# A change to a kernel

A Trainium2 kernel in raw Bass. Each change is traced through the code before it is run; then its result is given, and at the end why.

## The inputs

From the reference program:

~~~python
D_MODEL = 1024
BATCH = 1
SEQ = 1024
DEPTH = 1
D_MIX = D_MODEL
D_ATTN = D_MIX // 2
D_POOL = D_MIX - D_ATTN
HEAD_DIM = 64
N_Q_HEADS = D_ATTN // HEAD_DIM
N_KV_HEADS = 2
Q_PER_KV = N_Q_HEADS // N_KV_HEADS
D_KV = N_KV_HEADS * HEAD_DIM
WINDOW = 128
BLOCK = 128
N_BUCKETS = 32
MAX_DISTANCE = 128
POOL_WINDOWS = (2, 4, 8, 16)
N_POOL_GROUPS = len(POOL_WINDOWS)
POOL_GROUP = D_POOL // N_POOL_GROUPS
D_IN = 2 * D_ATTN + 2 * D_KV + 2 * D_POOL
EPS = 1e-6
NEG = -1e30
CHUNK = 64
N_PREV_CHUNKS = 8
BAND_CHUNKS = N_PREV_CHUNKS + 1
N_HEADS = 16
D_ATTN_2 = N_HEADS * HEAD_DIM
D_CONV = D_MODEL
CONV_WIDTH = 3
MAX_REL = 256
D_FF = 4 * D_MODEL
N_BRANCHES = 2
NEG_INF = -1e30
_drawn_inputs = setup_inputs
def setup_inputs(seed=0):
    out = dict(first_inputs(seed))
    for name, value in second_inputs(seed + 1).items():
        if name != "x":
            out[name + "_2"] = value
    return out
def setup_inputs(seed=0):
    import zlib
    import numpy as np
    out = dict(_drawn_inputs(seed))
    spreads = {}
    factors = {'attn_sink': 8.0,
     'q_norm_g_2': 8.0,
     'k_norm_g_2': 8.0,
     'rel_bias_2': 3.345,
     'conv_b_2': 7.381,
     'b_gate_2': 8.0}
    for name, (base, spread) in spreads.items():
        noise = np.random.default_rng([zlib.crc32(name.encode()), seed]).standard_normal(out[name].shape)
        drawn = base * np.exp(spread * noise) if base else spread * noise
        out[name] = __import__('jax').numpy.asarray(drawn.astype(out[name].dtype))
    for name, factor in factors.items():
        out[name] = (out[name] * factor).astype(out[name].dtype)
    return out
~~~

## The kernel

This version passes the check below. Parts that the changes do not touch are left out, as marked.

~~~python
import concourse.bass as bass
from concourse import mybir
from contextlib import ExitStack
import numpy as np
P = 128
T = 1024
NT = T // P
D = 1024
KB = D // P
CW = 256
HD = 64
EPS = 1e-6
# ... lines 13 to 32 left out
def program(nc, io, out):
    ctx = ExitStack()
    with ctx:
        def sb(stack, name, shape, dt=F32):
            return stack.enter_context(nc.sbuf_tensor(name, shape, dt))
        def sem(name):
            return ctx.enter_context(nc.semaphore(name))
# ... lines 40 to 53 left out
        w_raw = sb(ctx, "w_raw", [P, KB, CW])
        w_hi = [sb(ctx, f"w_hi{s}", [P, KB, CW], F32R) for s in range(2)] + [None]
        w_lo = [sb(ctx, f"w_lo{s}", [P, KB, CW], F32R) for s in range(2)] + [None]
# ... lines 57 to 81 left out
        raw_in = sem("raw_in")
        hi_done = sem("hi_done")
        split_done = sem("split_done")
# ... lines 85 to 92 left out
        def load_weights(sp, first, last):
            for s0, s1, w, row0, col0, wide in segs:
# ... lines 95 to 98 left out
                def one(n, c):
                    if not (isinstance(n, int) and n == 0):
                        sp.wait_ge(split_done, n)
                    if wide:
                        h, col = (c % 2, c // 2) if halves else (0, c)
                        sp.dma_start(halved(w_raw), wv[h][:, :, col0 + 512 * col:col0 + 512 * (col + 1)]).then_inc(raw_in, 16)
                    else:
                        sp.dma_start(w_raw[:, :, :], wv[0][:, :, bass.ds(c * CW + col0, CW)]).then_inc(raw_in, 16)
# ... lines 107 to 112 left out
        def pieces(slot, high_ready):
            for k in range(0, KB, 2):
                hi = nc.gpsimd.tensor_tensor(w_hi[slot][:, k:k + 2, :], w_raw[:, k:k + 2, :],
                                             zero[:, 0:1].unsqueeze(2).to_broadcast([P, 2, CW]), ALU.add)
            hi.then_inc(hi_done, 1)
            high_ready()
            for k in range(0, KB, 2):
                lo = nc.gpsimd.tensor_tensor(w_lo[slot][:, k:k + 2, :], w_raw[:, k:k + 2, :],
                                             w_hi[slot][:, k:k + 2, :].bitcast(F32), ALU.subtract)
            lo.then_inc(split_done, 1)
        def split_weights(pool, first, last, start, used, rolled=True):
            def one(n, slot):
# ... lines 125 to 127 left out
                pieces(slot, lambda: pool.wait_ge(hi_done, n + 1))
# ... lines 129 to 161 left out
        def fm_unit(pe, n, slot, fb, u, psl, ready=None, freed=None):
            if fb == 0:
                pe.wait_ge(split_done, n + 1)
            pe.wait_ge(ev_fm, u + 1)
            for k in range(KB):
# ... lines 167 to 169 left out
                last = three_passes(lambda h: ps[:, 2 * psl + h, :], w_hi[slot][:, k, cols], w_lo[slot][:, k, cols],
# ... lines 171 to 175 left out
        def fm_half(n, fb, psl, h):
            slot, cols = slot_of(n), slice(fb * P, (fb + 1) * P)
            for k in range(KB):
                last = three_passes(lambda _: ps[:, 2 * psl + h, :], w_hi[slot][:, k, cols], w_lo[slot][:, k, cols],
# ... lines 180 to 184 left out
        def phase_merge(start):
# ... lines 186 to 191 left out
            with ExitStack() as mem, nc.Block() as block:
# ... lines 193 to 221 left out
                def _(pe):
                    def unit(w, done, ready=None, release=False):
                        n, slot, psl = start + w // 2, slot_of(start + w // 2), (w + 2) % 4
                        if w % 2 == 0:
                            pe.wait_ge(split_done, n + 1)
                        for k in range(KB):
# ... lines 228 to 230 left out
                            last = three_passes(lambda h: ps[:, 2 * psl + h, :], w_hi[slot][:, k, cols], w_lo[slot][:, k, cols],
# ... lines 232 to 246 left out
                    high, low = halved(w_hi[slot_of(W_OUT2)]), halved(w_lo[slot_of(W_OUT2)])
                    pe.wait_ge(split_done, W_OUT2 + 1)
# ... lines 249 to 315 left out
                def _(dve):
# ... lines 317 to 325 left out
                    def low(source, k):
                        dve.wait_ge(n_hi.sem, hi0 + 8 * source + k + 1)
                        nc.vector.tensor_tensor(a_lo[:, k, :], row(source, k), a_hi[:, k, :].bitcast(F32),
                                                ALU.subtract).then_inc(n_lo.sem, 1)
# ... lines 330 to 365 left out
        def tm_unit(t, bank, col, slot, b_hi, b_lo, ks):
            for k in ks:
                last = three_passes(lambda h: ps[:, bank, col:col + CW], b_hi[:, k, t * P:(t + 1) * P],
                                    b_lo[:, k, t * P:(t + 1) * P], lambda h: w_hi[slot][:, k, :],
                                    lambda h: w_lo[slot][:, k, :], (0,), k == 0, k == KB - 1)
            return last
        def wide_unit(t, bank, slot, h):
            high, low = halved(w_hi[slot]), halved(w_lo[slot])
# ... lines 374 to 378 left out
        def wide_first(pe, n, slot, c):
            pe.wait_ge(split_done, n + 1)
# ... lines 381 to 383 left out
        def wide_second(pe, n, slot):
            pe.wait_ge(split_done, n + 1)
# ... lines 386 to 465 left out
        def phase_first():
# ... lines 467 to 500 left out
            with ExitStack() as mem, nc.Block() as block:
# ... lines 502 to 524 left out
                hi_part, lo_part = sem("hi_part_1"), sem("lo_part_1")
# ... lines 526 to 533 left out
                scored, maxed, exped, scaled = sem("scored_1"), sem("maxed_1"), sem("exped_1"), sem("scaled_1")
                turned, pthi, ptlo = sem("turned_1"), sem("pthi_1"), sem("ptlo_1")
                valued, o_half, o_done = sem("valued_1"), sem("o_half_1"), sem("o_done_1")
                def x_ready(eng, t):
                    eng.wait_ge(*row_in[t % 4].at(16 * (t // 4 + 1)))
                def both(t):
                    return ps[:, 2 * (t % 2):2 * (t % 2) + 2, :].rearrange("p b (f n) -> p (b f) n", n=P)
                def pt_bank(n, nk):
                    return ps[:, PT_BANK + n % 2, 0:nk * P].rearrange("p (j n) -> p j n", n=P)
                @block.sync
                def _(sp):
                    def load_x(t):
                        sp.dma_start(res[:, t, :], x_in[t * P:(t + 1) * P, :]).then_inc(row_in[t % 4].sem, 16)
                    def spread(ext, row, h0, h1, width, done):
                        sp.dma_start(ext[h0:h1].rearrange("h p n -> p h n"),
                                     row[h0:h1, :].unsqueeze(0).to_broadcast([P, h1 - h0, width])).then_inc(done, 16)
                    def load_bias(p):
                        if p >= 2:
                            sp.wait_ge(maxed, 16 * (p - 1))
                        for j in range(2):
                            sp.dma_start(bias[:, p % 2, j, LEFT:AFTER],
                                         bass.AP(ext1.tensor, (2 * p + j) * (P * 512) + 127, [[511, P], [1, WIN]])
                                         ).then_inc(bias_in[p % 2], 16)
                    load_x(0)
                    sp.dma_start(g_pre[:, :], io["pre_norm_g"].partition_broadcast(P)).then_inc(gain_in, 16)
                    load_x(1)
                    for part in range(4):
                        sp.dma_start(w_raw[:, 2 * part:2 * part + 2, :],
                                     io["w_in"][part * 2 * P:(part + 1) * 2 * P, 0:CW].rearrange("(k p) n -> p k n", p=P)
                                     ).then_inc(raw_part[part], 16)
                    load_x(2)
                    load_x(3)
                    for t in range(4, NT):
                        x_ready(sp, t - 4)
                        load_x(t)
                    sp.dma_start(sink_t[:, :], io["attn_sink"].partition_broadcast(P)).then_inc(sink_in, 16)
                    load_weights(sp, 1, 2)
                    sp.wait_ge(rows_st, 32)
                    spread(ext1, row1, 0, 2, 512, ext1_st)
                    sp.wait_ge(ext1_st, 16)
                    load_bias(0)
                    spread(ext1, row1, 2, 8, 512, ext1_st)
                    load_weights(sp, 2, 3)
                    sp.wait_ge(ext1_st, 32)
                    load_bias(1)
                    for n in (3, 4, 5, 6, 7, 8):
                        if n < 7:
                            spread(ext2, row2, 4 * (n - 3), 4 * (n - 3) + 4, 768, ext2_st)
                        load_weights(sp, n, n + 1)
                        if n == 4:
                            load_bias(2)
                        if n == 6:
                            load_bias(3)
                @block.gpsimd
                def _(pool):
                    nc.gpsimd.memset(zero[:, :], 0.0).then_inc(made, 1)
                    nc.gpsimd.memset(eps_t[:, :], EPS).then_inc(made, 1)
                    nc.gpsimd.memset(ident[:, :], 0.0).then_inc(made, 1)
                    pool.wait_ge(made, 3)
                    nc.gpsimd.affine_select(out=ident[:, :], in_=ident[:, :], compare_op=ALU.not_equal, fill=1.0,
# ... lines 594 to 607 stand in the diff
                    def turn_x(t):
                        pe.wait_ge(normed, t + 1)
                        if t >= 2:
                            pe.wait_ge(x_lo, t - 1)
                        for f in range(KB):
                            last = nc.tensor.transpose(ps[:, 2 * (t % 2) + f // 4, (f % 4) * P:(f % 4 + 1) * P],
                                                       res[:, t, f * P:(f + 1) * P], ident[:, :])
                        last.then_inc(turned_x, 1)
                    def project_kv(t):
                        pe.wait_ge(x_lo, t + 1)
                        if t >= 2:
                            pe.wait_ge(v_lo, t - 1)
                        for part in range(4):
                            if t == 0 and part < 3:
                                pe.wait_ge(lo_part, part + 1)
                            elif t == 0:
                                pe.wait_ge(split_done, 1)
                            last = tm_unit(t, KV_BANKS[t % 2], 0, 0, a_hi, a_lo, (2 * part, 2 * part + 1))
                        last.then_inc(kv_mm, 1)
                    def turn_k(t):
                        pe.wait_ge(kf_in, t + 1)
                        if t == 4:
                            pe.wait_ge(klo, 1)
                        nc.tensor.transpose(ps[:, KT_BANK, (t % 4) * P:(t % 4 + 1) * P], kf[:, t % 2, :],
                                            ident[:, :]).then_inc(kt, 1)
                    def fill(g0, g1):
                        for g in range(g0, g1):
                            x, k = g // KB, g % KB
                            chunk, fb, kind, index, half = fills[x]
                            if k == 0:
                                pe.wait_ge(split_done, chunk + 1)
                                if x >= 2 and fills[x - 2][2] == "q":
                                    pe.wait_ge(qlo, 2 * fills[x - 2][3] + fills[x - 2][4] + 1)
# ... lines 641 to 645 left out
                            last = three_passes(lambda _: ps[:, G_BANKS[x % 2], :], w_hi[slot][:, k, cols], w_lo[slot][:, k, cols],
# ... lines 647 to 656 left out
                        if n in (0, 6):
                            pe.wait_ge(klo, 1 + n // 6)
                        if n == 0:
                            pe.wait_ge(zeroed, 1)
                        if n >= 2:
                            pe.wait_ge(maxed, n - 1)
                        for kk in (k_hi, k_lo):
                            last = nc.tensor.matmul(ps[:, S_BANK + n % 2, c0:c0 + w], q_st[:, p % 2, j, b * P:(b + 1) * P],
                                                    kk[:, p // 2, k0 * P:k1 * P], start=kk is k_hi, stop=kk is k_lo)
                        last.then_inc(scored, 1)
                    def turn(n):
                        p, b, j = place(n)
                        c0, w = columns(b)
                        pe.wait_ge(scaled, n + 1)
                        if n >= 2:
                            pe.wait_ge(ptlo, n - 1)
                        for i in range(w // P):
                            last = nc.tensor.transpose(ps[:, PT_BANK + n % 2, i * P:(i + 1) * P],
                                                       prob[:, n % 3, c0 + i * P:c0 + (i + 1) * P], ident[:, :])
                        last.then_inc(turned, 1)
                    def values(m):
                        p, b, _ = place(2 * m)
                        k0, k1 = window(b)
                        pe.wait_ge(ptlo, 2 * m + 2)
                        if m >= 2:
                            pe.wait_ge(o_done, m - 1)
                        if m == 1:
                            pe.wait_ge(klo, 2)
                        for i in range(k1 - k0):
                            for pt in (pt_hi, pt_lo):
                                last = nc.tensor.matmul(ps[:, O_BANKS[m % 2], 0:2 * P], v_st[:, k0 + i, p // 2, :],
                                                        pt[:, m % 2, i, :], start=i == 0 and pt is pt_hi,
                                                        stop=i == k1 - k0 - 1 and pt is pt_lo)
                        last.then_inc(valued, 1)
# ... lines 691 to 700 stand in the diff
                        if s == 5:
                            fill(0, KB)
                    for t in range(4, NT - 1):
                        turn_k(t)
                    scores(0)
                    turn_k(NT - 1)
                    for n in range(STEPS + 1):
                        if n + 1 < STEPS:
                            scores(n + 1)
                        g0, g1 = (group_end(n - 1), group_end(n)) if n < STEPS else (0, 0)
                        middle = (g0 + g1) // 2
                        fill(g0, middle)
                        if n % 2 == 0 and n >= 2:
                            values(n // 2 - 1)
                        if n < STEPS:
                            turn(n)
                        fill(middle, g1)
                @block.scalar
                def _(act):
                    act.dma_start(tab2[:, :], io["rel_rev_2"]).then_inc(tab_in, 16)
                    act.dma_start(tab1[:, :], io["rel_bias"]).then_inc(tab_in, 16)
                    act.dma_start(onehot[:, :], io["onehot"]).then_inc(tab_in, 16)
                    act.sem_inc(ev_fm, 4)
                    act.wait_ge(made, 2)
                    nc.scalar.activation(stat[:, NT - 1, 5:6], eps_t[:, :], ACT.Sqrt)
                    def stats(t):
                        x_ready(act, t)
                        nc.scalar.activation(junk, res[:, t, :], ACT.Square, accum_out=stat[:, t, 0:1]).then_inc(squared, 1)
                        act.wait_ge(squared, t + 1)
                        nc.scalar.activation(stat[:, t, 1:2], stat[:, t, 0:1], ACT.Sqrt, scale=1.0 / D,
                                             bias=eps_t[:, :]).then_inc(rooted, 1)
                    def x_high(t):
                        act.wait_ge(turned_x, t + 1)
                        nc.scalar.activation(a_hi[:, :, t * P:(t + 1) * P], both(t), ACT.Copy).then_inc(x_hi, 1)
# ... lines 735 to 748 left out
                                                            ps[kv * HD:(kv + 1) * HD, KT_BANK, :], ACT.Copy)
                        last.then_inc(khi, 1)
                    def fill_out(x):
                        chunk, fb, kind, index, half = fills[x]
                        toks, bank = slice(half * 512, (half + 1) * 512), G_BANKS[x % 2]
                        act.wait_ge(mm_g, x + 1)
                        if kind == "q":
                            if index >= 2:
                                act.wait_ge(scored, 16 * (index - 2) + 8 * (half + 1))
                            for j in range(2):
                                rows = slice(j * HD, (j + 1) * HD)
                                last = nc.scalar.activation(q_st[rows, index % 2, j, toks], ps[rows, bank, :], ACT.Copy, scale=0.125)
                            last.then_inc(qhi, 1)
                        else:
                            row = index + (0 if kind == "a" else 4)
                            nc.scalar.activation(res[:, row, toks], ps[:, bank, :], ACT.Copy).then_inc(g_out, 1)
                    def exps(n):
                        p, b, j = place(n)
                        r0, r1 = reduced(b)
                        act.wait_ge(maxed, n + 1)
                        nc.scalar.activation(prob[:, n % 3, r0:r1], prob[:, n % 3, r0:r1], ACT.Exp, scale=-1.0,
                                             bias=st[:, n % 3, 0:1], accum_out=st[:, n % 3, 1:2]).then_inc(exped, 1)
                    def high(n):
                        p, b, j = place(n)
                        nk = columns(b)[1] // P
                        m = n // 2
                        act.wait_ge(turned, n + 1)
                        if m >= 2:
                            act.wait_ge(valued, m - 1)
                        nc.scalar.activation(pt_hi[:, m % 2, 0:nk, j * P:(j + 1) * P], pt_bank(n, nk), ACT.Copy).then_inc(pthi, 1)
                    def o_low_half(m):
                        act.wait_ge(valued, m + 1)
                        if m >= 2:
                            act.wait_ge(o_done, m - 1)
# ... lines 783 to 793 stand in the diff
                        if t == 2:
# ... lines 795 to 801 stand in the diff
                            k_high(0)
                        if t == 7:
                            fill_out(0)
                    kv_out(NT - 2)
                    kv_out(NT - 1)
                    for n in range(-1, STEPS + 1):
                        if n + 1 < STEPS:
                            exps(n + 1)
                        if n % 2 == 0 and n >= 2:
                            o_low_half(n // 2 - 1)
                        if 0 <= n < STEPS:
                            high(n)
                        if n == 0:
                            k_high(1)
                        for x in range(1, len(fills)):
                            if n == fill_slot(x) + 1:
                                fill_out(x)
                @block.vector
                def _(dve):
                    link = Chain(dve, chain)
                    dve.sem_inc(mm_tm, 16)
                    dve.sem_inc(ev_tm, 24)
                    dve.sem_inc(st_tm[0], 16)
                    dve.sem_inc(st_tm[1], 16)
                    nc.vector.memset(e1[:, :], NEG).then_inc(e_done, 1)
                    nc.vector.memset(e2[:, :], 0.0).then_inc(e_done, 1)
                    def diagonals():
                        dve.wait_ge(tab_in, 48)
                        dve.wait_ge(e_done, 2)
                        nc.vector.tensor_copy(e2[:, 0:383], tab2[:, 0:1].to_broadcast([16, 383])).then_inc(e_done, 1)
                        nc.vector.tensor_copy(e2[:, 383:767], tab2[:, 0:384]).then_inc(e_done, 1)
                        dve.wait_ge(e_mm, 1)
                        nc.vector.tensor_copy(e1[:, 127:384], ps[0:8, G_BANKS[0], 0:257]).then_inc(e_done, 2)
                    def norm(t):
# ... lines 836 to 846 left out
                    def x_low(t):
                        dve.wait_ge(x_hi, t + 1)
                        nc.vector.tensor_tensor(a_lo[:, :, t * P:(t + 1) * P], both(t),
                                                a_hi[:, :, t * P:(t + 1) * P].bitcast(F32), ALU.subtract).then_inc(x_lo, 1)
                    def v_low(t):
                        dve.wait_ge(v_hi, t + 1)
                        nc.vector.tensor_tensor(v_st[:, t, :, HD:P],
                                                ps[:, KV_BANKS[t % 2], P:2 * P].rearrange("p (v d) -> p v d", d=HD),
                                                v_st[:, t, :, 0:HD].bitcast(F32), ALU.subtract).then_inc(v_lo, 1)
                    def k_low(half):
                        dve.wait_ge(khi, half + 1)
                        toks = slice(half * 512, (half + 1) * 512)
                        for kv in range(2):
                            rows = slice(kv * HD, (kv + 1) * HD)
                            for side in range(2):
                                last = nc.vector.tensor_tensor(k_lo[side * HD:(side + 1) * HD, kv, toks], ps[rows, KT_BANK, :],
                                                               k_hi[rows, kv, toks].bitcast(F32), ALU.subtract)
                        last.then_inc(klo, 1)
                    def q_low(x):
# ... lines 866 to 868 left out
                        for j in range(2):
                            rows, other = slice(j * HD, (j + 1) * HD), slice((1 - j) * HD, (2 - j) * HD)
                            last = nc.vector.scalar_tensor_tensor(q_st[other, index % 2, j, toks], ps[rows, bank, :], 0.125,
                                                                  q_st[rows, index % 2, j, toks].bitcast(F32),
                                                                  ALU.mult, ALU.subtract)
# ... lines 874 to 877 left out
                        r0, r1 = reduced(b)
                        if n % 16 == 0:
                            dve.wait_ge(bias_in[p % 2], 32 * (p // 2 + 1))
                            for col in (BEFORE, AFTER):
                                link(nc.vector.tensor_copy(bias[:, p % 2, :, col:col + 1],
                                                           sink_t[:, 2 * p:2 * p + 2].unsqueeze(2)))
                        if n >= 3:
                            dve.wait_ge(turned, n - 2)
                        dve.wait_ge(scored, n + 1)
                        nc.vector.memset(st[:, s, 3:4], 0.0)
                        nc.vector.tensor_tensor_reduce(out=prob[:, s, r0:r1], in0=ps[:, S_BANK + n % 2, r0:r1],
                                                       in1=bias[:, p % 2, j, r0:r1], scale=-1.0, scalar=3.0e38,
                                                       op0=ALU.add, op1=ALU.min, accum_out=st[:, s, 0:1]).then_inc(maxed, 1)
                    def scale(n):
                        p, b, j = place(n)
                        s = n % 3
                        c0, w = columns(b)
                        dve.wait_ge(exped, n + 1)
                        link(nc.vector.reciprocal(st[:, s, 2:3], st[:, s, 1:2]))
                        nc.vector.tensor_scalar(prob[:, s, c0:c0 + w], prob[:, s, c0:c0 + w], st[:, s, 2:3], None,
                                                ALU.mult).then_inc(scaled, 1)
                    def low(n):
                        p, b, j = place(n)
                        nk = columns(b)[1] // P
                        at = (slice(None), n // 2 % 2, slice(0, nk), slice(j * P, (j + 1) * P))
                        dve.wait_ge(pthi, n + 1)
                        nc.vector.tensor_tensor(pt_lo[at], pt_bank(n, nk), pt_hi[at].bitcast(F32), ALU.subtract).then_inc(ptlo, 1)
                    def o_add(m):
                        p, b, _ = place(2 * m)
                        dve.wait_ge(o_half, m + 1)
                        for j in range(2):
                            cols = slice(j * P, (j + 1) * P)
                            last = nc.vector.tensor_tensor(o_all[j * HD:(j + 1) * HD, p, b * P:(b + 1) * P],
# ... lines 911 to 918 stand in the diff
                        if t >= 3:
                            v_low(t - 3)
                    x_low(NT - 1)
                    v_low(NT - 3)
                    k_low(0)
                    dve.wait_ge(x_lo, NT)
                    link(nc.vector.memset(ps[:, S_BANK:S_BANK + 2, BEFORE:LEFT], 0.0))
                    nc.vector.memset(ps[:, S_BANK:S_BANK + 2, AFTER:AFTER + 1], 0.0).then_inc(zeroed, 1)
                    dve.wait_ge(zeroed, 1)
                    q_low(0)
                    v_low(NT - 2)
                    v_low(NT - 1)
                    dve.wait_ge(sink_in, 16)
                    for n in range(-1, STEPS + 1):
                        if n + 1 < STEPS:
                            largest(n + 1)
                            scale(n + 1)
                        if n % 2 == 0 and n >= 2:
                            o_add(n // 2 - 1)
                        if 0 <= n < STEPS:
                            low(n)
                        if n == 0:
                            k_low(1)
                        for x in range(1, len(fills)):
                            if n == fill_slot(x) + 1 and fills[x][2] == "q":
                                q_low(x)
            for r in row_in:
                r.base += 32
        def phase_mix():
            windows = (2, 4, 8, 16)
            order = (3, 2, 1, 0)
            opened = 6
            P_BANK = 6
            with ExitStack() as mem, nc.Block() as block:
# ... lines 953 to 981 left out
                def _(pe):
                    def unit(i):
                        fb, slot = order[i] % 2, slot_of(W_U1 + i // 2)
                        pe.wait_ge(split_done, W_U1 + i // 2 + 1)
                        if i >= 2:
                            pe.wait_ge(u_out, 2 * i - 2)
                        for half in range(2):
                            for k in range(KB):
                                cols, toks = slice(fb * P, (fb + 1) * P), slice(half * 512, (half + 1) * 512)
                                last = three_passes(lambda _: ps[:, 2 * (i % 2) + half, :], w_hi[slot][:, k, cols],
                                                    w_lo[slot][:, k, cols], lambda _: a_hi[:, k, toks],
# ... lines 993 to 1006 left out
                    def out_part(k):
                        high, low = halved(w_hi[slot_of(W_OUT1)]), halved(w_lo[slot_of(W_OUT1)])
                        if k == 0:
                            pe.wait_ge(split_done, W_OUT1 + 1)
# ... lines 1011 to 1075 left out
                def _(dve):
# ... lines 1077 to 1080 left out
                    def low_a(j):
                        dve.wait_ge(hi_a, j + 1)
                        nc.vector.tensor_tensor(a_lo[:, j, :], res[:, j, :], a_hi[:, j, :].bitcast(F32),
                                                ALU.subtract).then_inc(lo_a, 1)
                    def window_mean(i):
# ... lines 1086 to 1101 left out
                        link(nc.vector.tensor_tensor(y[:, 0:8], y[:, 0:8], u[:, i % 2, 8:16], ALU.subtract))
                        link(nc.vector.tensor_tensor(y[:, T - 8:T], y[:, T - 8:T], u[:, i % 2, T:T + 8], ALU.subtract))
                        nc.vector.scalar_tensor_tensor(y[:, 8:T - 8], summed[:, 8:T - 8], 1.0 / w, u[:, i % 2, 16:T],
                                                       ALU.mult, ALU.subtract).then_inc(ydone, 1)
                        dve.wait_ge(ydone, i + 1)
                        dve.sem_inc(u_free, 1)
                    def y_low(i):
# ... lines 1109 to 1111 left out
                        nc.vector.tensor_tensor(y_lo[:, :], y[:, :], y_hi[:, :].bitcast(F32), ALU.subtract).then_inc(yl, 1)
# ... lines 1113 to 1118 left out
                    def low_p(i):
                        dve.wait_ge(hi_p, i + 1)
                        nc.vector.tensor_tensor(a_lo[:, 4 + order[i], :], res[:, 4 + order[i], :],
                                                a_hi[:, 4 + order[i], :].bitcast(F32), ALU.subtract).then_inc(lo_p, 1)
# ... lines 1123 to 1127 left out
                    nc.vector.tensor_tensor(pw_lo[:, :, :], pw[:, :, :], pw_hi[:, :, :].bitcast(F32),
                                            ALU.subtract).then_inc(pw_ok, 1)
# ... lines 1130 to 1148 left out
        def phase_norm(name, out_start, opened, x_src, gain, post_gain, x_dst, next_dst, next_col):
# ... lines 1150 to 1156 left out
            with ExitStack() as mem, nc.Block() as block:
                w_hi[2] = sb(mem, f"w_hi2_{name}", [P, KB, CW], F32R)
                w_lo[2] = sb(mem, f"w_lo2_{name}", [P, KB, CW], F32R)
# ... lines 1160 to 1190 left out
                def _(pool):
                    def split(n):
                        pool.wait_ge(raw_in, (n + 1) * 16)
                        pieces(slot_of(n), lambda: pool.wait_ge(hi_done, n + 1))
# ... lines 1195 to 1210 left out
                def _(pe):
                    def right(t):
                        if t == 0:
                            pe.wait_ge(split_done, O + 4)
# ... lines 1215 to 1233 left out
                    def next_half(t, h):
                        if h == 0:
                            if t == 0:
                                pe.wait_ge(split_done, O + 5)
# ... lines 1238 to 1240 left out
                        elif t == 0:
                            pe.wait_ge(split_done, O + 6)
                        wide_unit(t, t, slot_of(O + 4 + h), h).then_inc(next_b if h else next_a, 1)
                    pe.wait_ge(split_done, O + 1)
# ... lines 1245 to 1249 left out
                    pe.wait_ge(split_done, O + 2)
                    for t in range(NT):
                        wide_unit(t, t, slot_of(O + 1), 1).then_inc(n_mm_l.sem, 1)
                    pe.wait_ge(split_done, O + 3)
# ... lines 1254 to 1268 left out
                    else:
                        pe.wait_ge(split_done, O + 5)
# ... lines 1271 to 1334 left out
                def _(dve):
# ... lines 1336 to 1371 left out
                    def low(t):
                        dve.wait_ge(n_hi.sem, hi0 + t + 1)
                        nc.vector.tensor_tensor(a_lo[:, :, t * P:(t + 1) * P], both(t),
                                                a_hi[:, :, t * P:(t + 1) * P].bitcast(F32), ALU.subtract).then_inc(n_lo.sem, 1)
# ... lines 1376 to 1404 left out
        def phase_attention(pairs, src, q_col, k_col, v_col, back, ext, norm_gains, w_start, dst, ready_first, ready_rest):
# ... lines 1406 to 1413 left out
            with ExitStack() as mem, nc.Block() as block:
# ... lines 1415 to 1468 left out
                def _(pe):
# ... lines 1470 to 1508 left out
                    def product(chunk, x, ks, out_index):
                        fb, half = (x // 2) % 2, x % 2
                        slot = slot_of(w_start + (x + EARLY) // 4)
                        if 0 in ks:
                            if x % 4 == 0:
                                pe.wait_ge(split_done, chunk + 1)
                            pe.wait_ge(ev_h, out_index + 1)
                        for k in ks:
                            cols = slice(fb * P, (fb + 1) * P)
                            last = three_passes(lambda _: ps[:, G_BANK + x % 2, :], w_hi[slot][:, k, cols],
                                                w_lo[slot][:, k, cols],
# ... lines 1520 to 1524 left out
                    def product_part(i, n, h, last):
                        part = 2 * n + h
                        ends = (8 * KB * part // TAIL, 8 * KB * (part + 1) // TAIL) if last else (2 * part, 2 * part + 2)
# ... lines 1528 to 1664 left out
                def _(dve):
# ... lines 1666 to 1676 left out
                    def round_lo(head, slot, r):
                        dve.wait_ge(hi_r, head * 2 + (r + 1))
                        cols = slice(r * 512, (r + 1) * 512)
                        nc.vector.scalar_tensor_tensor(q_st[HD:P, slot, cols], ps[0:HD, T_BANK, :], gains[0:HD, 0:1],
                                                       q_st[0:HD, slot, cols].bitcast(F32), ALU.mult, ALU.subtract)
                        for side in range(2):
                            ins = nc.vector.scalar_tensor_tensor(k_lo[side * HD:(side + 1) * HD, slot, cols],
                                                                 ps[HD:P, T_BANK, :], gains[HD:P, 0:1],
                                                                 k_hi[HD:P, slot, cols].bitcast(F32),
                                                                 ALU.mult, ALU.subtract)
                        ins.then_inc(lo_r, 1)
                    def v_low(head, slot):
                        dve.wait_ge(hi_v, head + 1)
                        nc.vector.tensor_tensor(v_st[:, slot, :, HD:P], v_raw[:, :, :],
                                                v_st[:, slot, :, 0:HD].bitcast(F32), ALU.subtract)
# ... lines 1692 to 1712 left out
                    def body(i, first, last):
                        link = Chain(dve, dve_self, i * PER)
                        for n in range(STEPS + 2 if last else STEPS):
# ... lines 1716 to 1718 left out
                            def low():
                                if n <= STEPS and not (first and n < 1):
                                    m = n - 1
                                    dve.wait_ge(hi_p, i * STEPS + (m + 1))
                                    for sl, cnt, bank, cols in pt_groups(m):
                                        ins = nc.vector.tensor_tensor(pt_lo[:, sl:sl + cnt, cols],
                                                                      ps[:, bank, 0:cnt * P].rearrange("p (j n) -> p j n", n=P),
                                                                      pt_hi[:, sl:sl + cnt, cols].bitcast(F32), ALU.subtract)
# ... lines 1727 to 1756 left out
        combined, w_high, w_ready = sem("mlp_combined"), sem("mlp_w_high"), sem("mlp_w_ready")
# ... lines 1758 to 1762 left out
        def up_raw(p):
            a = raw_b[:, :, :].rearrange("p k (a n) -> p (k a) n", a=2) if p in ("m2", "m4", "m1", "m6") else w_raw[:, :, :]
            return a[:, 0:4, :] if p in ("m3", "m2", "m6") else a[:, 4:8, :]
        def up_sum(eng, p):
            a, b, op = {"m5": ("m5", "m3", ALU.add), "m2": ("m2", "m4", ALU.add), "m1": ("m1", "m3", ALU.add),
                        "m6": ("m6", "m1", ALU.subtract), "m7": ("m7", "m1", ALU.subtract)}[p]
# ... lines 1769 to 1778 left out
        def up_tile(p, fb, last=False):
            high, low = up_operand(p)
            wh, wl = up_quarter(w_hi, p, last), up_quarter(w_lo, p, last)
# ... lines 1782 to 1791 left out
        def load_up(sp, i, c):
            cols = io["w_up_2"][:, i * 512 + c * CW:i * 512 + (c + 1) * CW].rearrange("(k p) n -> p k n", p=P)
            dst = raw_b[:, :, :].rearrange("p k (a n) -> p (k a) n", a=2) if c else w_raw[:, :, :]
            sp.dma_start(dst, cols).then_inc(b_in if c else a_in, 16)
        def phase_norm_last(opened):
            O = W_OUT2
            RING, T_BANK = 4, 4
            with ExitStack() as mem, nc.Block() as block:
                w_hi[2] = sb(mem, "w_hi2_n3", [P, KB, CW], F32R)
                w_lo[2] = sb(mem, "w_lo2_n3", [P, KB, CW], F32R)
# ... lines 1802 to 1821 left out
                def _(sp):
# ... lines 1823 to 1830 left out
                    sp.wait_ge(split_done, O + 4)
# ... lines 1832 to 1838 left out
                def _(pool):
                    def split(n):
                        pool.wait_ge(raw_in, (n + 1) * 16)
                        pieces(slot_of(n), lambda: pool.wait_ge(hi_done, n + 1))
                    def up_split(n, p):
                        for k in range(0, 4, 2):
                            hi = nc.gpsimd.tensor_tensor(up_quarter(w_hi, p)[:, k:k + 2, :], up_raw(p)[:, k:k + 2, :],
                                                         zero[:, 0:1].unsqueeze(2).to_broadcast([P, 2, CW]), ALU.add)
                        hi.then_inc(w_high, 1)
                        pool.wait_ge(w_high, n)
                        for k in range(0, 4, 2):
                            lo = nc.gpsimd.tensor_tensor(up_quarter(w_lo, p)[:, k:k + 2, :], up_raw(p)[:, k:k + 2, :],
                                                         up_quarter(w_hi, p)[:, k:k + 2, :].bitcast(F32), ALU.subtract)
# ... lines 1852 to 1878 left out
                def _(pe):
                    def right(t):
                        if t == 0:
                            pe.wait_ge(split_done, O + 4)
# ... lines 1883 to 1898 left out
                    pe.wait_ge(split_done, O + 1)
# ... lines 1900 to 1904 left out
                    pe.wait_ge(split_done, O + 2)
                    for t in range(NT):
                        wide_unit(t, t, slot_of(O + 1), 1).then_inc(n_mm_l.sem, 1)
                    pe.wait_ge(split_done, O + 3)
# ... lines 1909 to 1959 left out
                def _(dve):
# ... lines 1961 to 1982 left out
                    def low(t):
                        dve.wait_ge(n_hi.sem, hi0 + t + 1)
                        toks = slice(t * P, (t + 1) * P)
                        nc.vector.tensor_tensor(a_lo[:, plain(t), toks], both(t)[:, plain(t), :],
                                                a_hi[:, plain(t), toks].bitcast(F32), ALU.subtract).then_inc(n_lo.sem, 1)
# ... lines 1988 to 1990 left out
                        nc.vector.tensor_tensor(diff[:, t % 2, :, :], turned_row(t, k0), turned_row(t, k1), ALU.subtract).then_inc(u_sum, 1)
                    def diff_low(t):
                        dve.wait_ge(u_hi, t + 1)
                        toks = slice(t * P, (t + 1) * P)
                        nc.vector.tensor_tensor(a_lo[:, summed(t), toks], diff[:, t % 2, :, :],
                                                a_hi[:, summed(t), toks].bitcast(F32), ALU.subtract).then_inc(u_lo, 1)
# ... lines 1997 to 2012 left out
        def phase_mlp():
# ... lines 2014 to 2016 left out
            UP_ADDS = (("m4", C21, ALU.add), ("m5", C11, ALU.subtract), ("m3", C12, ALU.add), ("m3", C22, ALU.add),
# ... lines 2018 to 2022 left out
            PART_SUMS = {"m5": (C21, C11, ALU.add), "m2": (C12, C22, ALU.add), "m1": (C22, C11, ALU.add),
                         "m6": (C12, C22, ALU.subtract), "m7": (C21, C22, ALU.subtract)}
# ... lines 2025 to 2028 left out
            DOWN_ADDS = {"m1": ((0, 0, ALU.add), (1, 1, ALU.add)), "m2": ((1, 0, ALU.add), (1, 1, ALU.subtract)),
                         "m3": ((0, 1, ALU.add), (1, 1, ALU.add)), "m4": ((0, 0, ALU.add), (1, 0, ALU.add)),
                         "m5": ((0, 0, ALU.subtract), (0, 1, ALU.add)), "m6": ((1, 1, ALU.add),), "m7": ((0, 0, ALU.add),)}
            SPLIT_UP = 20
            with ExitStack() as mem, nc.Block() as block:
# ... lines 2034 to 2036 left out
                r0, r1, r2 = (raw_b, raw_more[:, 1, :, :]), (raw_c, raw_more[:, 0, :, :]), (halved(w_raw), raw_more[:, 2, :, :])
# ... lines 2038 to 2048 left out
                def staged(s):
                    if s < 2:
                        return res[:, 2 * s:2 * s + 2, :].rearrange("p a (b n) -> p (a b) n", n=512)
                    return part[:, (s - 2) % 3, :, :]
# ... lines 2053 to 2179 left out
                def _(pool):
                    def up_low(i, p, last):
                        pool.wait_ge(w_high, i * 7 + (UP.index(p) + 1))
                        high, low = up_quarter(w_hi, p, last), up_quarter(w_lo, p, last)
                        for k in range(0, 4, 2):
                            ins = nc.gpsimd.tensor_tensor(low[:, k:k + 2, :], up_raw(p)[:, k:k + 2, :],
                                                          high[:, k:k + 2, :].bitcast(F32), ALU.subtract)
# ... lines 2187 to 2191 left out
                    for s in range(ND):
                        p, g, h = of(s)
                        pool.wait_ge(w_high, NU + s + 1)
                        for k in range(4):
                            ins = nc.gpsimd.tensor_tensor(down_slot(w_lo, s)[:, k, :], raw_of[p][h][:, k, :],
                                                          down_slot(w_hi, s)[:, k, :].bitcast(F32), ALU.subtract)
                        ins.then_inc(w_ready, 1)
                @block.tensor
                def _(pe):
# ... lines 2201 to 2234 left out
                    for s in range(ND):
# ... lines 2236 to 2239 left out
                        wh, wl = down_slot(w_hi, s), down_slot(w_lo, s)
# ... lines 2241 to 2254 left out
                def _(act):
                    def up_high(i, p, last=False):
                        nc.scalar.activation(up_quarter(w_hi, p, last), up_raw(p), ACT.Copy).then_inc(w_high, 1)
# ... lines 2258 to 2273 left out
                    def down_high(s):
# ... lines 2275 to 2281 left out
                        for k in range(0, 4, 2):
                            ins = nc.scalar.activation(down_slot(w_hi, s)[:, k:k + 2, :], raw_of[p][h][:, k:k + 2, :], ACT.Copy)
                        ins.then_inc(w_high, 1)
# ... lines 2285 to 2354 left out
                def _(dve):
                    def operand_low(n, p):
                        for t in range(4):
# ... lines 2358 to 2360 left out
                            nc.vector.tensor_tensor(low[:, :, toks], turned_sum(p, t), high[:, :, toks].bitcast(F32),
                                                    ALU.subtract).then_inc(u_lo, 1)
# ... lines 2363 to 2380 left out
                    def staged_low(s, ks):
                        for k in ks:
                            dve.wait_ge(u_hi, SPLIT_UP + 4 * s + k + 1)
                            nc.vector.tensor_tensor(down_operand(a_lo, s)[:, k, :], staged(s)[:, k, :],
                                                    down_operand(a_hi, s)[:, k, :].bitcast(F32), ALU.subtract).then_inc(u_lo, 1)
# ... lines 2386 to 2423 left out
                    def down_total(s):
                        p, g, h = of(s)
                        a, b, op = {"m3": (r0, r1, ALU.subtract), "m1": (r1, r2, ALU.add), "m6": (r0, r1, ALU.add),
                                    "m4": (r0, r2, ALU.subtract), "m7": (r0, r1, ALU.add)}[p]
# ... lines 2428 to 2482 left out
        part = sb(u_mem, "mlp_part", [P, 3, 4, 512])
# ... lines 2484 to 2537 left out
~~~

## The check

Each version is built for the chip and then run in the instruction-level simulator with its race detector on. The run must end, and the outputs must be finite and agree with the reference within bounds. A version can fail by a data race, a semaphore race, a deadlock, NaN or inf, wrong values, a read of memory that it has not written, or a refusal by the build. The simulator fills memory that was never written with NaN and refuses most reads of bytes that still belong to an earlier tile.

## Change 1, to the kernel above

~~~diff
--- before.py
+++ after.py
@@ -594,14 +594,11 @@
                                             base=0, pattern=[[-1, P]], channel_multiplier=1).then_inc(made, 1)
                     pool.wait_ge(made, 4)
                     pool.sem_inc(raw_in, 16)
-                    for part in range(4):
-                        if part < 3:
-                            pool.wait_ge(hi_part, part + 1)
-                        else:
-                            pool.wait_ge(hi_done, 1)
+                    for part in range(3):
+                        pool.wait_ge(hi_part, part + 1)
                         ks = slice(2 * part, 2 * part + 2)
                         nc.gpsimd.tensor_tensor(w_lo[0][:, ks, :], w_raw[:, ks, :], w_hi[0][:, ks, :].bitcast(F32),
-                                                ALU.subtract).then_inc(lo_part if part < 3 else split_done, 1)
+                                                ALU.subtract).then_inc(lo_part, 1)
                     split_weights(pool, 1, 8, 0, used, rolled=False)
                 @block.tensor
                 def _(pe):
@@ -691,10 +688,12 @@
                     pe.wait_ge(tab_in, 48)
                     nc.tensor.matmul(ps[0:8, G_BANKS[0], 0:257], tab1[:, :], onehot[:, :], start=True, stop=True).then_inc(e_mm, 1)
                     pe.wait_ge(made, 4)
-                    for s in range(NT + 1):
+                    turn_x(0)
+                    project_kv(0)
+                    for s in range(1, NT + 1):
                         if s < NT:
                             turn_x(s)
-                        if s >= 1:
+                        if s >= 2:
                             project_kv(s - 1)
                         if 2 <= s <= 5:
                             turn_k(s - 2)
@@ -783,11 +782,15 @@
                         nc.scalar.activation(o_tmp[:, m % 2, :], ps[HD:P, O_BANKS[m % 2], 0:2 * P], ACT.Copy).then_inc(o_half, 1)
                     stats(0)
                     stats(1)
-                    for part in range(4):
+                    def w_high(part):
                         act.wait_ge(raw_part[part], 16)
                         ks = slice(2 * part, 2 * part + 2)
                         nc.scalar.activation(w_hi[0][:, ks, :], w_raw[:, ks, :], ACT.Copy
                                              ).then_inc(hi_part if part < 3 else hi_done, 1)
+                    w_high(0)
+                    x_high(0)
+                    for part in range(1, 4):
+                        w_high(part)
                     for t in range(NT):
                         if t + 2 < NT:
                             stats(t + 2)
@@ -795,7 +798,8 @@
                             act.wait_ge(e_done, 6)
                             act.dma_start(row1, e1[:, :]).then_inc(rows_st, 16)
                             act.dma_start(row2, e2[:, :]).then_inc(rows_st, 16)
-                        x_high(t)
+                        if t:
+                            x_high(t)
                         if t >= 2:
                             kv_out(t - 2)
                         if t == 6:
@@ -911,8 +915,13 @@
                                                            ps[0:HD, O_BANKS[m % 2], cols], o_tmp[:, m % 2, cols], ALU.add)
                         last.then_inc(o_done, 1)
                     for t in range(NT):
+                        if t == 1:
+                            x_low(0)
+                            dve.wait_ge(hi_done, 1)
+                            nc.vector.tensor_tensor(w_lo[0][:, 6:8, :], w_raw[:, 6:8, :], w_hi[0][:, 6:8, :].bitcast(F32),
+                                                    ALU.subtract).then_inc(split_done, 1)
                         norm(t)
-                        if t >= 1:
+                        if t >= 2:
                             x_low(t - 1)
                         if t == 1:
                             diagonals()
~~~

### Trace

1. The diff, hunk by hunk.
 - Pool: its loop for chunk 0 now covers parts 0 to 2 only. Each part writes `w_lo[0]`, reads `w_raw` and `w_hi[0]`, and increments `lo_part`. Its wait on `hi_done` and its increment of `split_done` for chunk 0 are gone.
 - PE: `turn_x(0)` and `project_kv(0)` are peeled off in front of the loop, which now starts at s=1. PSUM banks 0 and 1, `KV_BANKS[0]`; `turned_x`, `kv_mm`.
 - ACT, first hunk: the four high parts become `w_high(part)`, with `x_high(0)` between parts 0 and 1. `w_hi[0]`, `a_hi`, `hi_part`, `hi_done`, `x_hi`.
 - ACT, second hunk: `x_high(t)` is skipped at t=0.
 - DVE: at t=1, before `norm(1)`, it runs `x_low(0)`, waits `hi_done` 1, subtracts into `w_lo[0][:, 6:8, :]` and increments `split_done`. The loop's `x_low(t - 1)` starts at t=2.

2. PE order. Before: turn_x(0), turn_x(1), project_kv(0), turn_x(2), project_kv(1). After: turn_x(0), project_kv(0), turn_x(1), turn_x(2), project_kv(1). At s=1 only `turn_x(1)` runs, and at s=8 only `project_kv(7)`. Every tile is turned and projected once. The `turn_k` line for 2 <= s <= 5 keeps its indices; s=0 matched no other printed branch.

3. Does the peeled start form a cycle? `turn_x(0)` needs `normed` 1, which DVE's `norm(0)` gives at t=0 after ACT's `stats(0)`. ACT then runs `w_high(0)`, which needs `raw_part[0]`, and `x_high(0)`, which needs `turned_x` 1. PE's earlier matmul needs `tab_in` 48, and ACT issues those three DMAs first. DVE's `x_low(0)` needs `x_hi` 1. PE's `project_kv(0)` needs `x_lo` 1, `lo_part` 1 to 3, then `split_done` 1.

4. Continuing that chain: `lo_part` 1 to 3 need `hi_part` 1 to 3, from `w_high(0..2)`. `split_done` 1 needs `hi_done` 1 from `w_high(3)`, whose waits are only on `raw_part`. DVE stands at `hi_done` before `norm(1)`, and ACT needs nothing of `norm(1)` until `x_high(1)`. PE's `turn_x(1)` needs `normed` 2, which follows. No cycle appears; `norm`'s body is left out, but its place behind `stats` is unchanged.

5. Indices of the x path. ACT: `x_high(0)` once, then t=1..7. DVE: `x_low(0)` at t=1, x_low(1) at t=2, x_low(6) at t=7, and `x_low(NT - 1)` after the loop. `turn_x(2)` rewrites banks 0 and 1 only after `x_lo` 1, which is x_low(0). The counts of `x_hi` and `x_lo` still equal tile plus one.

6. Is the new DVE subtract legal and are its inputs written? All three operands are [128, 2, 256] in SBUF starting at partition 0, so both inputs start in one quadrant. `w_raw[:, 6:8, :]` was landed by part 3's DMA: ACT waited `raw_part[3]` 16 and its `hi_done` increment carries that order to DVE. `w_hi[0][:, 6:8]` is written by that same ACT instruction. The reader, PE at part 3, waits `split_done` 1. This access closes.

7. Can another increment meet the waits on `split_done` 1? Pool's first increment of it is now in chunk 1. In `load_weights`, `sp.wait_ge(split_done, n)` with n=1 precedes the DMA that fills `w_raw` for chunk 1, and that DMA gives the `raw_in` increment expected before Pool splits chunk 1 (the wait in lines 125 to 127 is left out; its twins read `raw_in, (n + 1) * 16`, here 32, of which Pool's own `sem_inc` gives 16). So DVE's increment comes first, and Pool's second. `hi_done` is likewise 1 from ACT, then 2 from Pool after that load.

8. What else did `split_done` 1 protect? SP's chunk 1 load is `sp.dma_start(w_raw[:, :, :], ...)` in the narrow form, or `halved(w_raw)` in the wide one; both span all 8 k rows. In the old code the increment came from Pool's part 3, behind parts 0 to 2 on the Pool queue, so it stood for the whole run of Pool's reads of `w_raw`. Now it comes from DVE. Which edges lead into that DVE instruction? `x_hi` 1 (ACT), `hi_done` 1 (ACT parts 0 to 3), and DVE's own queue: `norm(0)` and `x_low(0)`. ACT's parts wait only on DMAs, `x_high(0)` on PE's transposes. None of those waits on Pool's `lo_part`. Pool's `made` increments precede its subtracts and say nothing of them.

9. Could SP be ordered behind Pool by another printed wait? Before `load_weights(sp, 1, 2)` it issues loads, waits `x_ready(sp, t - 4)` for rows 0 to 3, and loads `sink_t`. None of these depends on `lo_part`. The only printed waiter on `lo_part` is PE in `project_kv(0)`, and PE's resulting `kv_mm` is not waited for by SP. DVE does not wait for `project_kv(0)` before its increment either. Lines 95 to 98 of `load_weights` are left out and are not counted on.

10. Following it with numbers. Pool part 2 reads `w_raw[:, 4:6, :]`, 512 fp32 per partition, after `hi_part` 3. ACT then does part 3, 512 elements, roughly 0.6 µs by the Trainium skill's ScalarE page, and DVE's 512-element two-input subtract takes about 0.69 µs. The GPSIMD page puts a two-input elementwise instruction near 2.6 cycles per element, about 1.1 µs for 512, so Pool can lag ACT over three parts. SP passes `split_done` 1 as soon as DVE finishes, and its DMA then overwrites rows 4 and 5, and 0 to 3, with no edge from Pool's reads. DMA startup latency may let the values survive, but it is no ordering. The pair Pool read of `w_raw` parts 0 to 2 against the SP DMA write is unordered.

11. Are other buffers hit? `w_lo[0]` parts 0 to 2 reach PE through `lo_part` and part 3 through `split_done`. Pool's next write into slot 0 comes later on its own queue and behind its `used` guard, whose lines are left out. DVE writes rows 6 and 7 only, disjoint from Pool's rows 0 to 5. PSUM use is unchanged apart from the earlier KV unit in `KV_BANKS[0]`, still separate from the turn banks by their unchanged assignment.

12. Weighing. No deadlock and no ambiguous semaphore value was found, and the arithmetic is the same. The one fault is the lost write-after-read edge: `split_done` 1 no longer implies that Pool has finished reading `w_raw` when SP reloads it for chunk 1. It is missing on every schedule, so a detector that follows synchronisation should report it at that DMA. The forecast is a data race on `w_raw`; the remaining doubt is the omitted head of `load_weights`, and whether the detector needs actual overlap.

Verdict before the run: it fails with a data race (chance of passing: 12 in 100).

### Result

The version failed with a data race.

~~~text
RaceCondition: Single-core race (core 0)
WRITE(w_raw) without proper synchronization with prior op READ(w_raw) which is Pool instruction #10, but this WRITE is only synchronized with Pool instructions through #9. The current op is SDMA packets on HWDGE queue of SP (qSPDynamicHW) engines 0,1,2,3,4,5,6,7,8,9,10,11,12,13,14,15 (#14 on engine 0).
Prior Instruction I-117 :  PL TensorTensor wait:S[hi_part_1]>=1 out=[dt.float32r@w_lo0_set:[[2048, 128], [1, 512]]] in=[dt.float32@w_raw_set:[[2048, 128], [1, 512]], dt.float32@w_hi0_set:[[2048, 128], [1, 512]]] op=AluOpType.subtract  update:S[lo_part_1]++1
Current Instruction I-71 :  SP DMACopy wait:S[split_done]>=1 out=[dt.float32@w_raw_set:[[2048, 128], [256, 8], [1, 256]]] in=[dt.float32@in_w_in_dram_set+256:[[2304, 128], [294912, 8], [1, 256]]] queue=qSPDynamicHW mode=Copy oob_is_err=True cce_op=AluOpType.bypass single_packet=False ant_dge_precooked=True  update:S[raw_in]+=16
~~~

## Trying a fix

Steps 8 and 10 found this fault. Pool instruction #10 is I-117, one of the subtracts behind `lo_part`; I-71 is SP's chunk 1 load, waiting only for `split_done` 1. A wait for `lo_part` 3 on SP covers all three reads and leaves DVE's subtract unblocked.

~~~diff
--- before.py
+++ after.py
@@ -568,4 +568,5 @@
                         load_x(t)
                     sp.dma_start(sink_t[:, :], io["attn_sink"].partition_broadcast(P)).then_inc(sink_in, 16)
+                    sp.wait_ge(lo_part, 3)
                     load_weights(sp, 1, 2)
                     sp.wait_ge(rows_st, 32)
~~~

Pool increments `lo_part` exactly three times, so the new wait is reachable and orders all of Pool's reads before the reload; `split_done` 1 still covers ACT's and DVE's reads. No cycle arises: the three subtracts need `hi_part` 3, behind `raw_part` loads and `x_high(0)`, whose printed producers need nothing that SP issues later. No count changes. The remaining risk is a second fault in left-out lines, such as `norm` or the buffer behind `junk`. Chance of passing: 90 in 100.

The patched version passed the check.

The run confirms that waiting for `lo_part` 3 restores the missing order and that the moved work passes the whole check; the patched version was not run on a chip. The patch cures the fault and keeps every hunk of the change. It gives up a reload issued while the Pool still reads `w_raw`, which was the race itself. By the printed edges the same wait on DVE before its `split_done` subtract would serve too, but `norm(1)` would then wait for the Pool as well; it was not run.

## Why change 1 failed

The race message pairs SP's reload with the Pool's part 0 subtract, the one that waits for `hi_part` 1. A write must be ordered after every earlier read of the same bytes, not only after the last piece of the job. Before the change, the Pool's fourth subtract gave `split_done` 1 behind its three earlier reads on one queue, so a single value covered them all.

A chip has the same hole: the engines run in parallel and synchronise only through semaphores, and no semaphore edge leads from the Pool's three reads to SP's DMA. Late reads would mix chunk 1 weights into `w_lo[0]`; whether timing hides it was not measured.

The trace in hindsight. Step 8 decided it, by listing what leads into the DVE increment and finding no Pool read there; step 9 ruled out another printed wait. Both hold. Recounted: 186 + 0.833 x 512 is about 0.61 µs, (512 + 151) / 0.96 is about 0.69 µs, 2.6 x 512 / 1.2 is about 1.1 µs. Steps 7, 8 and 9 leaned on left-out lines: the Pool's `raw_in` wait, the bodies of `halved` and `norm`, and the head of `load_weights`. The result settles that the head adds no order behind the Pool's reads, and that I-71 takes the narrow form with all eight rows (`[256, 8]`). The patched version shows that the peeled start and the moved subtract build and run without deadlock in the simulator. The trace named no second fault, and the passing run showed none.

To carry over. When the last piece of a split job moves to another engine together with its completion increment, check every waiter on that semaphore, above all the one that refills the source buffer, for an edge from the pieces left on the old engine.
